# A change to a kernel

A Trainium2 kernel in Tile. Each change is traced through the code before it is run; then its result is given, and at the end why.

## The inputs

From the reference program:

~~~python
D_MODEL = 1024
BATCH = 1
SEQ = 4096
DEPTH = 1
CHUNK = 64
D_MIX = D_MODEL
SB_WIDTH = D_MIX // 2
SB_HEADS = 8
SB_HEAD_DIM = SB_WIDTH // SB_HEADS
SB_QBLOCK = 128
ML_WIDTH = D_MIX - SB_WIDTH
ML_HEADS = 4
ML_HEAD_DIM = ML_WIDTH // ML_HEADS
CONV_K = 4
N_IN = 4 * SB_WIDTH + 5 * ML_WIDTH + 2 * ML_HEADS
EPS = 1e-6
GATE_SCALE = 0.1
kernel_name = "hymba_stickbreaking_mlstm_block"
_drawn_inputs = setup_inputs
def setup_inputs(seed: int = 0) -> dict:
    key = jax.random.key(seed)
    ks = jax.random.split(key, 12)
    x = jax.random.normal(ks[0], (BATCH, SEQ, D_MODEL), jnp.float32)
    norm_g = 1.0 + 0.01 * jax.random.normal(ks[1], (DEPTH, D_MODEL), jnp.float32)
    col_scale = jnp.concatenate([jnp.ones((N_IN - 2 * ML_HEADS,), jnp.float32),
                                 jnp.full((2 * ML_HEADS,), GATE_SCALE, jnp.float32)])
    w_in = jax.random.normal(ks[2], (DEPTH, D_MODEL, N_IN), jnp.float32) * (D_MODEL ** -0.5) * col_scale
    b_igate = 0.1 * jax.random.normal(ks[3], (DEPTH, ML_HEADS), jnp.float32)
    b_fgate = (jnp.linspace(3.0, 6.0, ML_HEADS, dtype=jnp.float32)[None, :]
               + 0.01 * jax.random.normal(ks[4], (DEPTH, ML_HEADS), jnp.float32))
    conv_w = jax.random.normal(ks[5], (DEPTH, CONV_K, 2 * ML_WIDTH), jnp.float32) * (CONV_K ** -0.5)
    conv_b = 0.01 * jax.random.normal(ks[6], (DEPTH, 2 * ML_WIDTH), jnp.float32)
    head_norm_g = 1.0 + 0.01 * jax.random.normal(ks[7], (DEPTH, ML_WIDTH), jnp.float32)
    w_out = jax.random.normal(ks[8], (DEPTH, D_MIX, D_MODEL), jnp.float32) * (D_MIX ** -0.5)
    final_norm_g = 1.0 + 0.01 * jax.random.normal(ks[9], (D_MODEL,), jnp.float32)
    return {"x": x, "norm_g": norm_g, "w_in": w_in, "b_igate": b_igate, "b_fgate": b_fgate,
            "conv_w": conv_w, "conv_b": conv_b, "head_norm_g": head_norm_g,
            "w_out": w_out, "final_norm_g": final_norm_g}
def setup_inputs(seed=0):
    import zlib
    import numpy as np
    out = dict(_drawn_inputs(seed))
    spreads = {}
    factors = {'norm_g': 6.009,
     'b_igate': 200.0,
     'conv_b': 27.427,
     'head_norm_g': 200.0,
     'final_norm_g': 185.208}
    for name, (base, spread) in spreads.items():
        noise = np.random.default_rng([zlib.crc32(name.encode()), seed]).standard_normal(out[name].shape)
        drawn = base * np.exp(spread * noise) if base else spread * noise
        out[name] = __import__('jax').numpy.asarray(drawn.astype(out[name].dtype))
    for name, factor in factors.items():
        out[name] = (out[name] * factor).astype(out[name].dtype)
    return out
~~~

## The kernel

This version passes the check below. Parts that the changes do not touch are left out, as marked.

~~~python
from collections import defaultdict
from contextlib import ExitStack
import concourse.bass as bass
import concourse.tile as tile
from concourse import mybir
from concourse._compat import with_exitstack
from concourse.masks import make_identity
F32 = mybir.dt.float32
F32R = mybir.dt.float32r
F16 = mybir.dt.float16
I32 = mybir.dt.int32
AF = mybir.ActivationFunctionType
# ... lines 13 to 19 left out
NB = SEQ // 512
# ... lines 21 to 29 left out
T_SLOTS = 12
# ... lines 31 to 60 left out
def dense_pass(ctx, tc, x2, norm_g, win_k, wout_k, fn_g, out2, scr_u, scr_m, dram):
    nc = tc.nc
    V, G, A, PE, SP = nc.vector, nc.gpsimd, nc.scalar, nc.tensor, nc.sync
# ... lines 64 to 80 left out
    V.tensor_scalar(out=gk, in0=gp, scalar1=1.0 / SU, scalar2=None, op0=ALU.mult)
# ... lines 82 to 87 left out
    with tc.For_i(0, SB_H, 1) as h:
        for j, c0 in enumerate((C_SBQ, C_SBK, C_SBZ, C_SBV)):
            SP.dma_start(out=w4[:, j], in_=win_k[:, :, bass.ds(h * SB_D + c0, SB_D)])
# ... lines 91 to 110 left out
    G.iota(kpos, pattern=[[1, 512]], base=0, channel_multiplier=0, allow_small_or_imprecise_dtypes=True)
    qp0 = pl.tile([128, 1], F32, name="d_qp0")
    G.iota(qp0, pattern=[[0, 1]], base=0, channel_multiplier=1, allow_small_or_imprecise_dtypes=True)
# ... lines 114 to 127 left out
    with tc.For_i(0, SB_H // 2, 1) as pair:
        for odd in range(2):
# ... lines 130 to 132 left out
            with tc.For_i(0, NT, 1) as qb:
# ... lines 134 to 137 left out
                for kb in range(NB - 1, -1, -1):
                    PE.matmul(zps, qT, kT[:, kb * 512:(kb + 1) * 512], start=True, stop=True)
                    A.activation(out=bb, in_=zps, func=AF.Sigmoid, scale=-(SB_D ** -0.5))
                    A.activation(out=ss, in_=zps, func=AF.Sigmoid, scale=SB_D ** -0.5)
# ... lines 142 to 179 left out
        G.tensor_scalar(out=s1, in0=s1, scalar1=1.0 / DM, scalar2=EPS, op0=ALU.mult, op1=ALU.add)
        G.tensor_tensor(out=s1, in0=s1, in1=mh, op=ALU.pow)
        V.scalar_tensor_tensor(out=xt, in0=xt, scalar=s1, in1=fg, op0=ALU.mult, op1=ALU.mult)
        SP.dma_start(out=out2[bass.ds(i * 128, 128), :], in_=xt)
@with_exitstack
def main_pass(ctx, tc, x2, norm_g, win, win_k, b_ig, b_fg, conv_w, conv_b, hn_g, wout_k, fn_g,
              out2, scr_u, scr_m, scr_w, scr_M, scr_E, flag):
    nc = tc.nc
    V, G, A, PE, SP = nc.vector, nc.gpsimd, nc.scalar, nc.tensor, nc.sync
    const = ctx.enter_context(tc.tile_pool(name="const", bufs=1))
    wp = ctx.enter_context(tc.tile_pool(name="wp", bufs=1))
# ... lines 191 to 195 left out
    def ps_tile(tag, shape):
        nb = {"pj": 2, "zu": 3, "at": 1, "o": 2}[tag]
        return pp.tile(shape, F32, tag=tag, name="ps_" + tag, bufs=nb)
    PH = {"kl0": (2560, 1), "kl1": (2560, 1), "v": (2112, 5), "z": (2048, 4), "yx": (2048, 1),
          "bP": (2048, 2), "sA": (2048, 4), "ATh": (2048, 2), "ATl": (2048, 2), "O": (2048, 1),
# ... lines 201 to 204 left out
    def at(g, phase=None, fn=None):
        if phase is None:
            g, phase = g
        acts[g, phase].append(fn)
# ... lines 209 to 229 left out
    def split(h, l, src, eng_l=None):
        A.activation(out=h, in_=src, func=AF.Copy)
        (eng_l or V).tensor_tensor(out=l, in0=src, in1=h.bitcast(F32), op=ALU.subtract)
# ... lines 233 to 235 left out
    class Prep:
        def __init__(self, sid, pieces=None):
            self.sid, self.pieces = sid, pieces
        def top(self):
            m = sm.tile([128, 24], F32, tag="wm", name="wm")
            n = 0
            for r, _, _, _ in self.pieces:
                V.tensor_reduce(out=m[:, n:n + r.shape[1]], in_=r, op=ALU.max, axis=AX.X, apply_absolute_value=True)
                n += r.shape[1]
            mk = m[:, 0:n].rearrange("p (a k) -> p a k", k=KT)
            V.tensor_tensor(out=mk, in0=mk, in1=CT[:, 64:72].unsqueeze(1).to_broadcast([128, n // KT, KT]), op=ALU.mult)
            mx = sm.tile([128, 1], F32, tag="wx", name="wx")
            V.tensor_reduce(out=mx, in_=m[:, 0:n], op=ALU.max, axis=AX.X, apply_absolute_value=True)
            self.mb = sm.tile([128, 128], F32, tag="wmb", name="wmb")
            V.tensor_copy(out=self.mb, in_=mx[:, 0:1].to_broadcast([128, 128]))
        def scale(self):
            ps = ps_tile("zu", [128, 128])
            PE.transpose(ps, self.mb, idf)
            mx = sm.tile([128, 1], F32, tag="wx", name="wx")
            V.tensor_reduce(out=mx, in_=ps, op=ALU.max, axis=AX.X)
            V.tensor_scalar(out=mx, in0=mx, scalar1=1e-30, scalar2=1.0 / W_TOP, op0=ALU.max, op1=ALU.mult)
            V.reciprocal(out=SC[:, self.sid, 0:1], in_=mx)
            V.tensor_scalar(out=SC[:, self.sid, 1:2], in0=mx, scalar1=1.0 / SU, scalar2=None, op0=ALU.mult)
            self.gs = sm.tile([128, KT], F32, tag="wgs", name="wgs")
            V.tensor_scalar(out=self.gs, in0=CT[:, 64:72], scalar1=SC[:, self.sid, 0:1], scalar2=None, op0=ALU.mult)
        def split(self, engines):
            for (r, k0, h, l), e in zip(self.pieces, engines):
                self.mult(r, k0, e)
                A.activation(out=h, in_=r, func=AF.Copy)
                e.tensor_tensor(out=l, in0=r, in1=h, op=ALU.subtract)
        def mult(self, r, k0, e):
            kk, c = r.shape[1], r.shape[2]
            e.tensor_tensor(out=r, in0=r, in1=self.gs[:, k0:k0 + kk].unsqueeze(2).to_broadcast([128, kk, c]), op=ALU.mult)
        def mults(self):
            for r, k0, _, _ in self.pieces:
                self.mult(r, k0, G)
        def highs(self, dsts):
            self.pieces = [(r, k0) + tuple(d()) for (r, k0, _, _), d in zip(self.pieces, dsts)]
# ... lines 274 to 288 left out
    def w_raw(box, rawap):
# ... lines 290 to 292 left out
        box.append(r)
    def w_move(sid, c0, when, dsts):
        prep = Prep(sid)
        raws = [[] for _ in dsts]
        steps = (lambda: prep.top(), lambda: prep.scale(), lambda: prep.mults(), lambda: prep.highs(dsts), lambda: prep.lows())
        for i in range(len(dsts)):
            at(when[0], fn=lambda i=i: w_raw(raws[i], win_k[:, :, c0 + 128 * i:c0 + 128 * i + 128]))
        def begin():
            prep.pieces = [(r[0], 0, None, None) for r in raws]
        at((when[0][0], "post"), fn=begin)
        for w, fn in zip(when[1:], steps):
            at(w, fn=fn)
    def w_first(sid, dst, c0, tag, eng_l=G):
        pieces = []
        for j in range(2):
            r = ph_tile(tag, [128, 4, 128])
            SP.dma_start(out=r, in_=win_k[:, 4 * j:4 * j + 4, c0:c0 + 128])
            pieces.append((r, 4 * j, dst[:, 0, 4 * j:4 * j + 4, :], dst[:, 1, 4 * j:4 * j + 4, :]))
# ... lines 311 to 325 left out
        (eng_l or V).tensor_tensor(out=u[:, 1], in0=src, in1=u[:, 0], op=ALU.subtract)
        u_store(p)
    def x_in(p):
        t = us[p] = stage()
        SP.dma_start(out=t, in_=x2[p * 128:(p + 1) * 128, :])
    rnorm = {}
    def u_stats(p):
        t = us[p]
        ss = rnorm[p] = sm.tile([128, 1], F32, tag="ss", name="ss")
        ss2 = sm.tile([128, 2], F32, tag="ss2", name="ss2")
        for half in range(2):
            A.activation(out=ph_tile("yx", [128, 512]), in_=t[:, half * 512:(half + 1) * 512], func=AF.Square, scale=DM ** -0.5 / SU,
                         accum_out=ss2[:, half:half + 1])
        G.tensor_scalar(out=ss, in0=ss2[:, 0:1], scalar1=ss2[:, 1:2], scalar2=EPS / SU ** 2, op0=ALU.add, op1=ALU.add)
        G.tensor_tensor(out=ss, in0=ss, in1=mhalf[:, 0:1], op=ALU.pow)
    def u_scale(p):
        t = us[p]
        V.tensor_scalar(out=t, in0=t, scalar1=rnorm.pop(p), scalar2=None, op0=ALU.mult)
    ggrid = []
    def grid_consts():
        one = ph_tile("yx", [128, 32])
        gs = const.tile([128, 4, 32], F32R, name="gs")
        V.tensor_reduce(out=one, in_=idf.rearrange("p (a j) -> p j a", a=4), op=ALU.add, axis=AX.X)
        for a in range(4):
            V.tensor_copy(out=gs[:, a, :], in_=one)
        ggrid.append(gs)
# ... lines 352 to 358 left out
    def grid_stats(p):
        t = us[p].rearrange("p (k b i) -> p k b i", k=KT, b=4)
        ss4 = sm.tile([128, 4], F32, tag="ss4", name="ss4")
        for b in range(4):
            A.activation(out=ph_tile("yx", [128, KT, 32]), in_=t[:, :, b, :], func=AF.Square, scale=DM ** -0.5 / SU,
                         accum_out=ss4[:, b:b + 1])
        sq = gq4[p] = sm.tile([128, 2, 4], F32R, tag="sq", name="sq")
        G.tensor_copy(out=sq[:, 0, :], in_=ss4)
        G.tensor_tensor(out=sq[:, 1, :], in0=ss4, in1=sq[:, 0, :].bitcast(F32), op=ALU.subtract)
    def grid_sum(p):
        ps = ps_tile("zu", [128, 2, 4])
# ... lines 370 to 372 left out
        V.tensor_reduce(out=r4, in_=ps.rearrange("p e b -> p b e"), op=ALU.add, axis=AX.X)
        G.tensor_scalar(out=r4, in0=r4, scalar1=EPS / SU ** 2, scalar2=None, op0=ALU.add)
        G.tensor_tensor(out=r4, in0=r4, in1=mhalf, op=ALU.pow)
# ... lines 376 to 388 left out
    def u_T(p, half):
        t, u = us[p], u_of(p)
        ks = slice(4 * half, 4 * half + 4)
        ps = ps_tile("zu", [128, 4, 128])
# ... lines 393 to 396 left out
        V.tensor_tensor(out=u[:, 1, ks, :], in0=ps, in1=u[:, 0, ks, :], op=ALU.subtract)
# ... lines 398 to 401 left out
    def t_quantum(g, wt, B, finish):
        run(g, "pre")
        ps = ps_tile("pj", [128, 512])
# ... lines 405 to 412 left out
        run(g, "post")
    def n_mm(ps, p, w, c0, n, first, last, passes=None):
# ... lines 415 to 417 left out
        for j, (i, k) in enumerate(order):
            a, b = ops[i]
            PE.matmul(ps[:, c0:c0 + n], u[:, a, k, :], w[:, b, k, 0:n],
                      start=first and j == 0, stop=last and j == len(order) - 1)
    def sb_nat(sw, Q, i):
        ps = ps_tile("pj", [128, 512])
        n_mm(ps, 4 * Q + i, WN[sw], 0, 264 if sw == 0 else 256, True, True)
        fin_v(sw, 4 * Q + i, ps)
# ... lines 426 to 441 left out
    def sb_scales(s):
        for pair in range(2):
            q, k = (inv(WTS[s, f"{n}{pair}"]) for n in "qk")
            for j, f in enumerate((1.0, -1.0)):
                V.tensor_scalar(out=SX[:, s, pair, j:j + 1], in0=q, scalar1=f * SB_D ** -0.5 / S_QKV ** 2, scalar2=k,
                                op0=ALU.mult, op1=ALU.mult)
    def sb_zscales(s):
        for pair in range(2):
            V.tensor_scalar(out=SX[:, s, pair, 2:3], in0=inv(WTS[s, f"z{pair}"]), scalar1=1.0 / (S_QKV * S_A),
                            scalar2=inv(WNS[s]), op0=ALU.mult, op1=ALU.mult)
    def sb_carry(pair):
        G.tensor_copy(out=kh[:, 2 * pair:2 * pair + 2, 0:128], in_=kh[:, 2 * pair:2 * pair + 2, 512:640])
        G.tensor_copy(out=kl[pair][:, :, 0:128], in_=kl[pair][:, :, 512:640])
    def fin_z(sid, key, tag):
        def f(ps):
            t = ph_tile(tag, [128, 512])
            A.activation(out=t, in_=ps, func=AF.Sigmoid, scale=inv(sid))
            if key[0] == "sb":
                c = ph_tile("zc", [128, 512])
                A.activation(out=c, in_=ps, func=AF.Copy, scale=SX[:, key[1] // NB, key[2], 2:3])
# ... lines 462 to 466 left out
    def fin_q(pair):
        def f(ps):
            a, b = 2 * pair, 2 * pair + 1
            lo, hi = slice(0, 64), slice(64, 128)
            A.activation(out=qs[lo, a, :], in_=ps[lo], func=AF.Copy, scale=S_QKV)
            A.activation(out=qs[hi, b, :], in_=ps[hi], func=AF.Copy, scale=S_QKV)
            for d, e, h in ((hi, lo, a), (lo, hi, b)):
# ... lines 474 to 476 left out
    def fin_k(pair):
        def f(ps):
            a, b = 2 * pair, 2 * pair + 1
            lo, hi = slice(0, 64), slice(64, 128)
            for d, e, h in ((lo, hi, a), (hi, lo, b)):
                A.activation(out=kh[d, h, 128:640], in_=ps[d], func=AF.Copy, scale=S_QKV)
                SP.dma_start(out=kh[e, h, 128:640], in_=kh[d, h, 128:640])
            for e, odd, h in ((lo, 0, a), (hi, 1, b)):
# ... lines 485 to 487 left out
    def fin_v(s, p, ps, scale=S_QKV, gate_scale=None):
        t = ph_tile("v", [128, 4, 128], F16)
        src = ps[:, 0:256].rearrange("p (h d) -> p h d", h=4)
        A.activation(out=t[:, :, 0:64], in_=src, func=AF.Copy, scale=scale)
        V.scalar_tensor_tensor(out=t[:, :, 64:128], in0=src, scalar=scale, in1=t[:, :, 0:64],
                               op0=ALU.mult, op1=ALU.subtract)
        vt[p] = t
        if s == 0:
            V.tensor_scalar(out=GR[:, p % NT, :], in0=ps[:, 256:264], scalar1=gate_scale or inv(WNS[s]), scalar2=None, op0=ALU.mult)
    def s1(s, B, u):
        head, half = divmod(u, 2)
        pair, odd = divmod(head, 2)
        z = ps_tile("zu", [128, 2, 256])
# ... lines 501 to 504 left out
        b = ph_tile("bP", [128, 2, 256])
        sg = ph_tile("sA", [128, 2, 256])
        A.activation(out=b, in_=z, func=AF.Sigmoid, scale=SX[:, s, pair, 1:2])
        A.activation(out=sg, in_=z, func=AF.Sigmoid, scale=SX[:, s, pair, 0:1])
# ... lines 509 to 516 left out
        V.tensor_tensor_scan(out=bf, data0=bf, data1=D1[:, ::-1], initial=1.0, op0=ALU.mult, op1=ALU.max)
        G.tensor_tensor(out=sg[:, :, 0:255], in0=sg[:, :, 0:255], in1=b[:, :, 1:256], op=ALU.mult)
# ... lines 519 to 522 left out
    def s2(B, u):
# ... lines 524 to 526 left out
        ps = ps_tile("at", [128, 4, 128])
# ... lines 528 to 533 left out
        h = ph_tile("ATh", [128, 4, 128], F16)
        l = ph_tile("ATl", [128, 4, 128], F16)
        A.activation(out=h[:, i:, :], in_=ps[:, i:, :], func=AF.Copy, scale=S_A)
        V.scalar_tensor_tensor(out=l[:, i:, :], in0=ps[:, i:, :], scalar=S_A, in1=h[:, i:, :], op0=ALU.mult, op1=ALU.subtract)
        ust[B, u] = (h, l)
    otile = {}
    def av(s, head, blocks, first=False):
        o = otile[head]
        for (p, q, t, n) in blocks:
            if p < s * NT:
                continue
            q0 = q * 128
            PE.matmul(o[:, q0:q0 + 128 * n], vt[p][:, head, :], t, start=first, stop=False, skip_group_check=True)
# ... lines 547 to 557 left out
    def s3b(s, B, u):
        head, half = divmod(u, 2)
        if half == 0:
            hl = ust.pop((B, u))
            otile[head] = ps_tile("o", [128, 512])
# ... lines 563 to 572 left out
    def s_flush(B):
        sg = lastd.pop("d")
        ps = ps_tile("at", [128, 4, 128])
        PE.transpose(ps[:, 0, :], sg[:, 1, 128:256], idf)
        h = ph_tile("ATh", [128, 4, 128], F16)
        l = ph_tile("ATl", [128, 4, 128], F16)
        A.activation(out=h[:, 0, :], in_=ps[:, 0, :], func=AF.Copy, scale=S_A)
        V.scalar_tensor_tensor(out=l[:, 0, :], in0=ps[:, 0, :], scalar=S_A, in1=h[:, 0, :], op0=ALU.mult, op1=ALU.subtract)
# ... lines 581 to 584 left out
    def sb_out(s, B, head):
# ... lines 586 to 592 left out
        V.tensor_tensor(out=t[d], in0=o[d], in1=t[d], op=ALU.add)
        if odd:
            z = zs.pop(("sb", B, pair))
# ... lines 596 to 601 left out
    def gate_T(b, which):
        ps = ps_tile("zu", [4, 512])
# ... lines 604 to 613 left out
    def gate_e(b):
        A.activation(out=gt["fa"], in_=gt["fa"], func=AF.Exp, scale=-1.0)
# ... lines 616 to 620 left out
        V.tensor_tensor(out=fm, in0=fm, in1=fa, op=ALU.subtract)
# ... lines 622 to 627 left out
        V.tensor_tensor(out=a, in0=ir, in1=bb, op=ALU.subtract)
# ... lines 629 to 640 left out
        V.tensor_tensor(out=v3(R[0:4]), in0=mp[:, 4 * b:4 * b + 4].unsqueeze(2).to_broadcast([4, 4, 128]), in1=v3(M), op=ALU.subtract)
        V.tensor_tensor(out=v3(R[32:36]), in0=v3(a), in1=v3(M)[:, :, 127:128].to_broadcast([4, 4, 128]), op=ALU.subtract)
        V.scalar_tensor_tensor(out=R[64:68], in0=bb, scalar=-1.0, in1=M, op0=ALU.mult, op1=ALU.subtract)
# ... lines 644 to 647 left out
    def gate_cols(b):
        ps = ps_tile("zu", [128, 4, 128])
# ... lines 650 to 652 left out
        V.tensor_copy(out=COLS[:, 4 * b:4 * b + 4, :, :], in_=src[:, :, 1:4, 0:4])
    ys, mD, mE, mK, mC, mH, mvt = {}, {}, {}, {}, {}, {}, {}
    def fin_conv(sid, s, b, hh, isk):
        grp = (4 if isk else 0) + 2 * s + hh
        hl = halo[:, 2 * hh + isk, :]
        def f(ps):
# ... lines 659 to 663 left out
            A.activation(out=raw[:, 3:515], in_=ps, func=AF.Copy, scale=inv(sid))
            A.activation(out=y, in_=raw[:, 3:515], func=AF.Identity, scale=CT[:, 24 + grp:25 + grp], bias=CT[:, 32 + grp:33 + grp])
# ... lines 666 to 671 left out
    def fin_vo(sw, p, ps):
# ... lines 673 to 675 left out
        A.activation(out=t[:, 0:260].rearrange("p (h e) -> p h e", h=2)[:, :, 0:128],
                     in_=ps[:, 0:256].rearrange("p (h e) -> p h e", h=2), func=AF.Copy, scale=inv(WNS[sw]))
        A.activation(out=t[:, 260:516], in_=ps[:, 256:512], func=AF.Sigmoid, scale=inv(WBS[sw]))
# ... lines 679 to 681 left out
    def ml_load(s, b):
        for hh in range(2):
            h = 2 * s + hh
            mD[hh] = ph_tile("bP", [128, 4, 128])
            mE[hh] = ph_tile("sA", [128, 4, 128])
# ... lines 687 to 693 left out
        V.tensor_tensor(out=D, in0=D, in1=col(b, 2, h).to_broadcast([128, 4, 128]), op=ALU.subtract)
        G.affine_select(out=D, in_=D, pattern=[[0, 4], [1, 128]], base=0, channel_multiplier=-1,
                        compare_op=ALU.is_ge, fill=1e30)
    def ml_exp(hh):
        A.activation(out=mD[hh], in_=mD[hh], func=AF.Exp, scale=-1.0)
    def m1(s, b, hh):
        h = 2 * s + hh
        yq, yk = ys[hh, 0], ys[hh, 1]
        sc = ps_tile("zu", [128, 4, 128])
        kt = ps_tile("at", [128, 4, 128])
# ... lines 704 to 707 left out
        V.tensor_tensor(out=mD[hh], in0=sc, in1=mD[hh], op=ALU.mult)
        kw = ph_tile("ATh", [128, 4, 128])
        V.tensor_tensor(out=kw, in0=kt, in1=col(b, 0, h).to_broadcast([128, 4, 128]), op=ALU.mult)
# ... lines 711 to 713 left out
        V.tensor_copy(out=dec[hh], in_=mE[hh][:, :, 127])
        V.tensor_tensor(out=e, in0=e, in1=ys[hh, 0], op=ALU.mult)
    dec = [const.tile([128, 4], F32, name=f"dec{i}") for i in range(2)]
    def m2(s, b, hh, p0):
# ... lines 718 to 723 left out
        for half, tag in ((0, "o"), (1, "zu")):
            ps = ps_tile(tag, [128, 2, 130])
            for j in range(2):
                c = 2 * half + j
                PE.matmul(ps[:, j, :], mK[hh][:, c, :], vaug(p0 + c, hh), start=True, stop=True)
            for j in range(2):
                c = 2 * half + j
                V.scalar_tensor_tensor(out=C[:, c + 1, :], in0=C[:, c, :], scalar=dec[hh][:, c:c + 1], in1=ps[:, j, :],
                                       op0=ALU.mult, op1=ALU.add)
    def m3(s, b, hh, p0):
        h = 2 * s + hh
        H = ph_tile("ATl", [128, 4, 128])
        dn = sm.tile([128, 4], F32, tag="dn", name="dn")
        bs = sm.tile([128, 4, 6], F32, tag="bs", name="bs")
        mv = sm.tile([128, 4, 2], F32, tag="mv", name="mv")
        qe = mE[hh]
        tiles = []
        for half in range(2):
            ps = ps_tile("zu", [128, 2, 130])
            for j in range(2):
                c = 2 * half + j
                PE.matmul(ps[:, j, :], mD[hh][:, c, :], vaug(p0 + c, hh), start=True, stop=False)
                PE.matmul(ps[:, j, :], qe[:, c, :], mC[hh][:, c, :], start=False, stop=True)
            tiles.append(ps)
            A.activation(out=dn[:, 2 * half:2 * half + 2], in_=ps[:, :, 128], func=AF.Abs)
        V.tensor_tensor(out=dn, in0=dn, in1=COLS[:, 4 * b:4 * b + 4, 1, h], op=ALU.max)
        V.reciprocal(out=dn, in_=dn)
        for c in range(4):
            V.scalar_tensor_tensor(out=H[:, c, :], in0=tiles[c // 2][:, c % 2, 0:128], scalar=dn[:, c:c + 1],
                                   in1=mvt[p0 + c][:, 260 + hh * 128:388 + hh * 128], op0=ALU.mult, op1=ALU.mult)
        for c in range(4):
            V.bn_stats(out=bs[:, c, :], in_=H[:, c, :])
            V.bn_aggr(out=mv[:, c, :], in_=bs[:, c, :])
        rs = sm.tile([128, 4], F32, tag="rs", name="rs")
        G.tensor_scalar(out=rs, in0=mv[:, :, 1], scalar1=EPS, scalar2=None, op0=ALU.add)
        G.tensor_tensor(out=rs, in0=rs, in1=mhalf, op=ALU.pow)
        mH[hh] = (H, mv, rs)
    def m3b(hh):
        H, mv, rs = mH[hh]
        for c in range(4):
            V.tensor_scalar(out=H[:, c, :], in0=H[:, c, :], scalar1=mv[:, c, 0:1], scalar2=rs[:, c:c + 1],
                            op0=ALU.subtract, op1=ALU.mult)
    def m4(s, b, hh):
        h = 2 * s + hh
        H = mH[hh][0]
        ps = ps_tile("at", [128, 4, 128])
        for c in range(4):
            PE.transpose(ps[:, c, :], H[:, c, :], idf)
        z = zs.pop(("ml", hh))
        V.scalar_tensor_tensor(out=z, in0=ps.rearrange("p c l -> p (c l)"), scalar=CT[:, 96 + h:97 + h], in1=z,
                               op0=ALU.mult, op1=ALU.mult)
        mix_store(z, b, 4 + h)
    WT, WN, WB = {}, {}, {}
    WTS, WNS, WBS = {}, {}, {}
    def sb_cols(s):
        return {"z0": C_SBZ + 256 * s, "z1": C_SBZ + 256 * s + 128, "q0": C_SBQ + 256 * s, "q1": C_SBQ + 256 * s + 128,
                "k0": C_SBK + 256 * s, "k1": C_SBK + 256 * s + 128}
    def ml_cols(s):
        return {"z0": C_MZ + 256 * s, "z1": C_MZ + 256 * s + 128, "q0": C_MQ + 256 * s, "q1": C_MQ + 256 * s + 128,
                "k0": C_MK + 256 * s, "k1": C_MK + 256 * s + 128}
    ORD = ["z0", "z1", "q0", "k0", "q1", "k1"]
    ORD2 = ["q0", "k0", "q1", "k1", "z0", "z1"]
    def sb_g(B):
        return SB_SLOTS * B
    def ml_g(B):
        return SB_TOTAL + ML_SLOTS * B
    c_g = SB_TOTAL + ML_TOTAL
    def blk_g(Q):
        return sb_g(Q) if Q < 2 * NB else ml_g(Q - 2 * NB)
    for B in range(2 * NB):
        s = B // NB
        for u in range(8):
            g = sb_g(B) + 5 + u
            at(g, "pre", lambda s=s, B=B, u=u: s1(s, B, u))
            at(g, "mid", lambda B=B, u=u: s1b(B, u))
            at(g + 2, "pre", lambda B=B, u=u: s2(B, u))
            at(g + 3, "pre", lambda s=s, B=B, u=u: s3(s, B, u))
            at(g + 3, "mid", lambda s=s, B=B, u=u: s3b(s, B, u))
        nxt = (B + 1) % NB != 0
        for pair in range(2):
            g = sb_g(B) + 8 + 4 * pair
            if nxt:
# ... lines 806 to 813 stand in the diff
    at(g + 3, "pre", lambda: s_flush2(2 * NB - 1))
    for p in range(4, 128 + 4):
        Q, i = divmod(p, 4)
        gq = blk_g(Q - 1)
        if p < NT:
            if Q == 1:
                at(gq + i, "pre", lambda p=p: x_in(p))
                at(gq + 1 + i, "pre", lambda p=p: (u_stats(p), u_scale(p)))
                gu = gq + i + 3
                at(gu, "pre", lambda p=p: u_T(p, 0))
                at(gu, "mid", lambda p=p: u_T(p, 1))
                at(gu, "post", lambda p=p: u_store(p))
            else:
                gu = gq + 2 * i
                at(gu - 7, "pre", lambda p=p: x_grid(p))
                at(gu - 5, "mid", lambda p=p: grid_stats(p))
                at(gu - 3, "pre", lambda p=p: grid_sum(p))
                at(gu - 2, "mid", lambda p=p: grid_scale(p))
                at(gu - 1, "pre", lambda p=p: grid_T(p))
                at(gu + 1, "pre", lambda p=p: u_split(p, V if p % 2 else G))
        elif p < 128:
            at(gq + 1 + i, "pre", lambda p=p: u_load(p))
    for b in range(NB):
        g = sb_g(NB + b)
        at(g, "pre", lambda b=b: gate_T(b, 0))
        at(g + 1, "pre", lambda b=b: gate_T(b, 1))
        at(g + 2, "mid", lambda b=b: gate_e(b))
        at(g + 4, "pre", lambda b=b: gate_ln(b))
        at(g + 4, "mid", lambda: G.memset(R, 0.0))
        at(g + 5, "pre", lambda b=b: gate_rows(b))
        at(g + 6, "pre", lambda b=b: gate_max(b))
        at(g + 7, "mid", lambda b=b: gate_args(b))
        at(g + 10, "mid", lambda b=b: gate_exp(b))
        at(g + 11, "pre", lambda b=b: gate_cols(b))
    for B in range(2 * NB):
        s, b = divmod(B, NB)
        g = ml_g(B)
        p0 = 4 * (2 * NB + B)
        at(g + 5, "post", lambda s=s, b=b: ml_load(s, b))
        for hh in range(2):
            at(g + 6 + hh, "post", lambda s=s, b=b, hh=hh: ml_prep(s, b, hh))
            at(g + 7 + hh, "mid", lambda hh=hh: ml_exp(hh))
            at(g + 7 + hh, "mid", lambda hh=hh: m_qe(hh))
            at(g + 8 + hh, "post", lambda s=s, b=b, hh=hh: m1(s, b, hh))
            at(g + 10 + hh, "pre", lambda s=s, b=b, hh=hh, p0=p0: m2(s, b, hh, p0))
            at(g + 11 + hh, "mid", lambda s=s, b=b, hh=hh, p0=p0: m3(s, b, hh, p0))
            at(g + 12 + hh, "mid", lambda hh=hh: m3b(hh))
            at(g + 14 + hh, "pre", lambda s=s, b=b, hh=hh: m4(s, b, hh))
    def dst_T(key):
        def f():
            WT[key] = wt_tile()
            return WT[key][:, 0], WT[key][:, 1]
        return f
    def dst_N(store, sw, tag, i):
        def f():
            if sw not in store:
                store[sw] = wn_tile(tag)
            return [store[sw][:, j, :, 128 * i:128 * i + 128] for j in range(2)]
        return f
    for name in ORD:
        WTS[0, name] = new_sid()
    WNS[0] = new_sid()
    def steps(g, *offs):
        return [(g + o, ph) for o, ph in offs]
    for sw in range(1, 4):
        cols = sb_cols(sw) if sw < 2 else ml_cols(sw - 2)
        sb = sw < 3
        for i, name in enumerate(ORD):
            gi = blk_g(NB * sw - 7 + i)
            WTS[sw, name] = new_sid()
            if sb:
                when = steps(gi, (0, "pre"), (1, "pre"), (2, "mid"), (3, "post"), (7, "mid"), (7, "post"))
            else:
                when = steps(gi, (4, "pre"), (5, "mid"), (6, "mid"), (6, "post"), (8, "pre"), (8, "post"))
            w_move(WTS[sw, name], cols[name], when, [dst_T((sw, name))])
        gi = blk_g(NB * sw - 1)
# ... lines 890 to 903 stand in the diff
    def total_top(src, n, top, out_scale, out_back, back):
        ps = ps_tile("zu", [128, 8])
        PE.matmul(ps[:, 0:n], ones, src, start=True, stop=True)
        mx = sm.tile([128, 1], F32, tag="wx", name="wx")
        V.tensor_reduce(out=mx, in_=ps[:, 0:n], op=ALU.max, axis=AX.X)
        V.tensor_scalar(out=mx, in0=mx, scalar1=1e-30, scalar2=1.0 / top, op0=ALU.max, op1=ALU.mult)
        V.reciprocal(out=out_scale, in_=mx)
        V.tensor_scalar(out=out_back, in0=mx, scalar1=back, scalar2=None, op0=ALU.mult)
    def wo_top(i):
        box = []
        def ld():
            r = stage()
            SP.dma_start(out=r, in_=wout_k[:, i, :])
            box.append(r)
        at(g3 + 2 * i, "pre", ld)
        at(g3 + 2 * i + 1, "mid", lambda: V.tensor_reduce(out=wom[:, i:i + 1], in_=box.pop(), op=ALU.max, axis=AX.X,
                                                         apply_absolute_value=True))
    for i in range(KT):
        wo_top(i)
    at(g3 + 17, "pre", lambda: total_top(wom, 8, M_TOP, SO[:, 0:1], SO[:, 1:2], 1.0))
    TW = []
    def tw_alloc():
        for _ in range(3):
            TW.append([wp.tile([128, 4, 512], F16, tag="wT", name="wT", bufs=T_SLOTS) for _ in range(2)])
        t = wp.tile([128, 2, 4, 512], F16, tag="wna", name="wna", bufs=2)
        TW.append([t[:, 0], t[:, 1]])
    at(g3 + 17, "post", tw_alloc)
    def wo_build(j, g):
        w, ops, tmp = [], {}, {}
        def ld():
            for k in (j, 4 + j):
                r = stage()
                SP.dma_start(out=r, in_=wout_k[:, k, :])
                w.append(r)
        def scale(i):
            A.activation(out=w[i], in_=w[i], func=AF.Copy, scale=SO[:, 0:1])
            ops.update({0: w[0][:, 0:512]} if i == 0 else {2: w[1][:, 0:512], 4: w[1][:, 512:1024]})
        def combine(i):
            b11, b12, b21, b22 = w[0][:, 0:512], w[0][:, 512:1024], w[1][:, 0:512], w[1][:, 512:1024]
            t = stage()
            if i == 0:
                t1, t2 = t[:, 0:512], t[:, 512:1024]
                G.tensor_tensor(out=t1, in0=b12, in1=b11, op=ALU.subtract)
                G.tensor_tensor(out=t2, in0=b22, in1=t1, op=ALU.subtract)
                ops.update({1: t1, 3: t2})
            else:
                t3, t4 = t[:, 0:512], t[:, 512:1024]
                G.tensor_tensor(out=t3, in0=b22, in1=b12, op=ALU.subtract)
                G.tensor_tensor(out=t4, in0=b21, in1=ops[3], op=ALU.subtract)
                ops.update({5: t3, 6: t4})
        def parts(o):
            if o < 4:
                return TW[o][0][:, j, :], TW[o][1][:, j, :]
            if o not in tmp:
                if o == 6:
                    tmp[o] = wp.tile([128, 2, 512], F16, tag="kh", name="wo6")
                else:
                    tmp[o] = ph_tile(("O", "zc")[o - 4], [128, 2, 512], F16)
            return tmp[o][:, 0, :], tmp[o][:, 1, :]
        def high(os):
            for o in os:
                A.activation(out=parts(o)[0], in_=ops[o], func=AF.Copy)
        def low(os):
            for o in os:
                h, l = parts(o)
                G.tensor_tensor(out=l, in0=ops[o], in1=h, op=ALU.subtract)
        def put():
            for o in (4, 5, 6):
                SP.dma_start(out=scr_w[o - 4, :, :, j, :], in_=tmp[o])
        at(g, "pre", ld)
        at(g + 3, "pre", lambda: scale(0))
        at(g + 4, "pre", lambda: scale(1))
        at(g + 5, "post", lambda: combine(0))
        at(g + 6, "mid", lambda: combine(1))
        at(g + 5, "mid", lambda: high((0, 2, 4)))
        at(g + 7, "pre", lambda: high((1, 3)))
        at(g + 7, "mid", lambda: high((5, 6)))
        for o, gw in (((0, 2), (6, "post")), ((4, 1), (7, "mid")), ((3, 5), (8, "pre")), ((6,), (8, "mid"))):
            at(g + gw[0], gw[1], lambda o=o: low(o))
        at(g + 10, "pre", put)
    for j in range(4):
        wo_build(j, g3 + 20 + ML_SLOTS * j)
    def tw_load(o):
# ... lines 987 to 989 left out
        TW.append(t)
# ... lines 991 to 1004 left out
    def m_load(p):
        mt[p] = []
        for i in (2 * p, 2 * p + 1):
# ... lines 1008 to 1012 left out
            for j in range(2):
                t = ph_tile("zv"[p % 2], [128, 4, 128])
                SP.dma_start(out=t, in_=scr_m[i, :, 4 * j:4 * j + 4, :])
                mt[p].append(t)
# ... lines 1017 to 1026 left out
    def m_scale(p, js):
        for j in js:
            A.activation(out=mt[p][j], in_=mt[p][j], func=AF.Copy, scale=un[p][:, 4:5])
    def m_combine(p):
# ... lines 1031 to 1034 left out
        else:
            s1, s3, s2, s4 = (ph_tile("sA", [128, 4, 128]) for _ in range(4))
        G.tensor_tensor(out=s1, in0=a21, in1=a22, op=ALU.add)
        G.tensor_tensor(out=s2, in0=s1, in1=a11, op=ALU.subtract)
        G.tensor_tensor(out=s4, in0=a12, in1=s2, op=ALU.subtract)
        G.tensor_tensor(out=s3, in0=a11, in1=a21, op=ALU.subtract)
# ... lines 1041 to 1058 left out
        V.scalar_tensor_tensor(out=t, in0=ps, scalar=un[p][:, 5:6], in1=t, op0=ALU.mult, op1=ALU.add)
    def c_square(p, i, half):
# ... lines 1061 to 1063 left out
        A.activation(out=ph_tile("kl0", [128, 512]), in_=xt[t][:, half * 512:(half + 1) * 512], func=AF.Square, scale=DM ** -0.5,
# ... lines 1065 to 1068 left out
    def c_step(p, o):
        if o == 0:
            cps[p] = [ps_tile(tag, [128, 512]) for tag in ("pj", "o", "zu")]
# ... lines 1072 to 1096 left out
        G.tensor_scalar(out=ss, in0=ss2[:, 0:1], scalar1=ss2[:, 1:2], scalar2=EPS, op0=ALU.add, op1=ALU.add)
        G.tensor_tensor(out=ss, in0=ss, in1=mhalf[:, 0:1], op=ALU.pow)
# ... lines 1099 to 1103 left out
            V.scalar_tensor_tensor(out=hsl, in0=hsl, scalar=ss, in1=fng[half], op0=ALU.mult, op1=ALU.mult)
            if i == NT - 1:
                SP.dma_start(out=out2[i * 128:(i + 1) * 128, half * 512:(half + 1) * 512], in_=hsl)
        if i < NT - 1:
            SP.dma_start(out=out2[i * 128:(i + 1) * 128, :], in_=t)
    seq = []
    for p in range(NP):
        seq += [(p, 0), (p - 1, 6)] if p else [(p, 0)]
        seq += [(p, o) for o in ((1, 2, 3, 4, 5) if p < NP - 1 else (1, 3, 2, 5, 4, 6))]
    where = {po: n for n, po in enumerate(seq)}
    def atp(t, fn):
        at(c_g + t // 2, "mid" if t % 2 else "pre", fn)
    for p in range(NP):
        t0 = where[p, 0]
        for i in (2 * p, 2 * p + 1):
            atp(t0 - 5, lambda i=i: x_load(i))
        atp(t0 - 15, lambda p=p: m_load(p))
        atp(t0 - 12, lambda p=p: m_top(p, (0, 1)))
        atp(t0 - 10, lambda p=p: m_top(p, (2, 3)))
        atp(t0 - 8, lambda p=p: m_bound(p))
        atp(t0 - 7, lambda p=p: m_scale(p, (2, 3)))
        atp(t0 - 6, lambda p=p: m_scale(p, (0, 1)))
        atp(t0 - 6, lambda p=p: m_combine(p))
        atp(t0 - 5, lambda p=p: m_high(p, (0, 2, 6)))
        atp(t0 - 3, lambda p=p: m_high(p, (1, 3)))
        atp(t0 - 2, lambda p=p: m_high(p, (4, 5)))
        atp(t0 - 2, lambda p=p: m_low(p, (0, 1)))
        atp(t0 - 1, lambda p=p: m_low(p, (2, 3)))
        atp(t0, lambda p=p: m_low(p, (4, 5, 6)))
        n = where[p, 4] + 1 if p == NP - 1 else where[p, 5] + 1
        atp(n, lambda p=p: c_norm(2 * p))
        atp(n + 1, lambda p=p: c_out(2 * p))
        n = where[p, 6] + 1
        atp(n, lambda p=p: c_norm(2 * p + 1))
        atp(n + 1, lambda p=p: c_out(2 * p + 1))
    with tc.manual_schedule():
        x_in(0)
        crow = ph_tile("O", [128, 3, 128])
        A.dma_start(out=crow[0:8, 0, :], in_=norm_g[0].rearrange("(g p) -> g p", p=128))
        G.memset(mhalf, -0.5)
        A.activation(out=mp[:, 0:1], in_=mhalf[0:4, 0:1], func=AF.Square)
        make_identity(nc, idf)
        pn = WN[0] = wn_tile("wna")
        for name in ORD:
            WT[0, name] = wt_tile()
        vraw = wp.tile([128, KT, 264], F32, tag="wna", name="vraw", bufs=2)
        for j in range(2):
            SP.dma_start(out=vraw[:, 4 * j:4 * j + 4, 0:256], in_=win_k[:, 4 * j:4 * j + 4, C_SBV:C_SBV + 256])
        SP.dma_start(out=vraw[:, :, 256:264], in_=win_k[:, :, C_G:C_G + 8])
        x_in(1)
        pv = Prep(WNS[0], [])
        V.memset(acc, 0.0)
        G.memset(D1, 0.0)
        G.memset(ones, 1.0)
        G.memset(D1[:, 255:256], 1.0)
        V.memset(mp[:, 0:1], 0.0)
        V.memset(R, 0.0)
        def consts(j, n, c):
            ps = ps_tile("zu", [128, 128])
            PE.transpose(ps[:, 0:n], crow[0:n, j, :], idf[0:n, 0:n])
            V.tensor_copy(out=CT[:, c:c + n], in_=ps[:, 0:n])
        def wfill(name, tag):
            return w_first(WTS[0, name], WT[0, name], sb_cols(0)[name], tag)
        u32 = {}
        def u_first(p):
            t, u = us.pop(p), u_of(p)
            u32[p] = wt_tile().rearrange("p a k t -> p (a k t)").bitcast(F32).rearrange("p (k t) -> p k t", k=KT)
            for half in range(2):
                ks = slice(4 * half, 4 * half + 4)
                ps = ps_tile("zu", [128, 4, 128])
                for k in range(4):
                    c = (4 * half + k) * 128
                    PE.transpose(ps[:, k, :], t[:, c:c + 128], idf)
                if half:
                    A.activation(out=u32[p][:, ks, :], in_=ps, func=AF.Copy)
                else:
                    V.tensor_copy(out=u32[p][:, ks, :], in_=ps)
        def u_parts(p, eng):
            u = u_of(p)
            A.activation(out=u[:, 0], in_=u32[p], func=AF.Copy)
# ... lines 1184 to 1191 stand in the diff
            fin_v(0, p, vps.pop(p), SV[:, 0:1], 1.0 / SU)
        def v_top():
            m = sm.tile([128, 24], F32, tag="wm", name="wm")
            V.tensor_reduce(out=m[:, 0:KT], in_=vraw, op=ALU.max, axis=AX.X, apply_absolute_value=True)
            mx = sm.tile([128, 1], F32, tag="wx", name="wx")
            V.tensor_reduce(out=mx, in_=m[:, 0:KT], op=ALU.max, axis=AX.X)
            pv.mb = sm.tile([128, 128], F32, tag="wmb", name="wmb")
            V.tensor_copy(out=pv.mb, in_=mx[:, 0:1].to_broadcast([128, 128]))
        def v_scale():
            pv.scale()
            V.tensor_scalar(out=SV, in0=SC[:, WNS[0], 0:1], scalar1=S_QKV, scalar2=None, op0=ALU.mult)
        def gk(k0):
            return CT[:, 64 + k0:68 + k0].unsqueeze(2).to_broadcast([128, 4, 264])
        warm = ps_tile("o", [128, 512])
        for i in range(WARM):
            PE.matmul(warm[:, 0:128], idf, idf, start=True, stop=True)
# ... lines 1208 to 1253 stand in the diff
        sb_zero(0)
        sb_zero(1)
        SP.dma_start(out=crow[0:32, 1, :], in_=conv_w[0].rearrange("t (g p) -> (t g) p", p=128))
        SP.dma_start(out=crow[32:40, 1, :], in_=conv_b[0].rearrange("(g p) -> g p", p=128))
# ... lines 1258 to 1275 stand in the diff
        at(10, "post", lambda: G.tensor_tensor(out=pn[:, 1], in0=vraw, in1=pn[:, 0], op=ALU.subtract))
        def const_rest():
            consts(1, 40, 0)
            consts(2, 4, 96)
            grid_consts()
            kc = CT[:, 0:40].rearrange("p (t g) -> p t g", t=5)[:, :, 4:8]
            V.tensor_scalar(out=kc, in0=kc, scalar1=128.0 ** -0.5, scalar2=None, op0=ALU.mult)
        at(4, "mid", const_rest)
        for Q in range(4 * NB):
            g = blk_g(Q)
            sw = Q // NB
            b = Q % NB
            if sw < 2:
                sid = {name: WTS[sw, name] for name in ORD}
                fin = {"z0": fin_z(sid["z0"], ("sb", Q, 0), "z"), "z1": fin_z(sid["z1"], ("sb", Q, 1), "z"),
                       "q0": fin_q(0), "q1": fin_q(1), "k0": fin_k(0), "k1": fin_k(1)}
                order = ORD if Q else ORD2
            else:
                s = sw - 2
                sid = {name: WTS[sw, name] for name in ORD}
                fin = {"z0": fin_z(sid["z0"], ("ml", 0), "zml"), "z1": fin_z(sid["z1"], ("ml", 1), "zml"),
                       "q0": fin_conv(sid["q0"], s, b, 0, 0), "k0": fin_conv(sid["k0"], s, b, 0, 1),
                       "q1": fin_conv(sid["q1"], s, b, 1, 0), "k1": fin_conv(sid["k1"], s, b, 1, 1)}
                order = ORD if Q == 2 * NB else ORD2
            for i, name in enumerate(order):
                t_quantum(g + (i if Q else 2 + i), WT[sw, name], Q, fin[name])
            if Q == 0:
                continue
            if sw < 2:
                for i in range(4):
                    gi = g + 6 + i // 2
                    run(gi, "pre" if i % 2 == 0 else "mid")
                    sb_nat(sw, Q, i)
                    if i % 2:
                        run(gi, "post")
            else:
                for i in range(4):
                    gi = g + 6 + i
                    run(gi, "pre")
                    ps = ps_tile("pj", [128, 512])
                    n_mm(ps, 4 * Q + i, WN[sw], 0, 256, True, True)
                    run(gi, "mid")
                    n_mm(ps, 4 * Q + i, WB[sw], 256, 256, True, True)
                    fin_vo(sw, 4 * Q + i, ps)
                    run(gi, "post")
        at(c_g + 2, "post", load_fng)
        def flag_max(src, dst, n):
            pt = ps_tile("zu", [n, src.shape[0]])
            PE.transpose(pt, src, idf[0:src.shape[0], 0:src.shape[0]])
            V.tensor_reduce(out=dst, in_=pt, op=ALU.max, axis=AX.X)
        at(c_g + 8, "mid", lambda: flag_max(acc, accT, 2))
        at(c_g + 9, "mid", lambda: flag_max(accT, flag, 1))
        for n, (p, o) in enumerate(seq):
            run(c_g + n // 2, "mid" if n % 2 else "pre")
            c_step(p, o)
            if n % 2:
                run(c_g + n // 2, "post")
        for g in range(c_g + len(seq) // 2, c_g + len(seq) // 2 + 4):
            for phase in ("pre", "mid", "post"):
                run(g, phase)
        assert not acts, list(acts)[:10]
_INS = ["x", "norm_g", "w_in", "b_igate", "b_fgate", "conv_w", "conv_b", "head_norm_g", "w_out", "final_norm_g"]
_OUTS = [((1, 4096, 1024), "float32")]
def kernel(**inputs):
    import numpy as _np
    import concourse.bacc as _bacc
    import concourse.tile as _tile
    from concourse import mybir as _mybir
    from concourse.bass_utils import run_bass_kernel_spmd as _run
    nc = _bacc.Bacc("TRN2", target_bir_lowering=False, num_devices=1)
    arrays, args = {}, []
    for name in _INS:
        a = _np.ascontiguousarray(inputs[name])
        arrays[f"in_{name}_dram"] = a
        args.append(nc.dram_tensor(f"in_{name}_dram", a.shape, _mybir.dt.from_np(a.dtype), kind="ExternalInput").ap())
    for i, (shape, dtype) in enumerate(_OUTS):
        dt = _mybir.dt.from_np(_np.dtype(dtype))
        args.append(nc.dram_tensor(f"out_{i}_dram", shape, dt, kind="ExternalOutput").ap())
    with _tile.TileContext(nc) as tc:
        hymba_kernel(tc, *args)
# ... lines 1356 to 1358 left out
~~~

## The check

Each version is built for the chip and then run in the instruction-level simulator with its race detector on. The run must end, and the outputs must be finite and agree with the reference within bounds. A version can fail by a data race, a semaphore race, a deadlock, NaN or inf, wrong values, a read of memory that it has not written, or a refusal by the build. The simulator fills memory that was never written with NaN and refuses most reads of bytes that still belong to an earlier tile. Tile gives a tile its slot at its first write; tiles of one tag take their slots in the order in which the code first writes them, while other ready work may be reordered; a deadlock over slots is found when the kernel is built. The race detector takes semaphore waits and drains, with what follows from them, as order. Queue order serves between TensorE's matmuls and transposes, except in the row-tile case below; on another engine it does not order a compute instruction's write after an earlier compute instruction's read, whatever the distance. It also counts as data races, when nothing orders them, two engines on one PSUM bank and 32-partition quadrant, reads included; two matmuls from different row tiles of one tiling mode into one bank and quadrant; and two Pool instructions in which different Q7 cores both read or both write the same 16 partitions, the cores being counted from each operand's start partition. A wait on an engine's compute instruction covers its earlier compute instructions. Most reads of SBUF or PSUM bytes last written under another tensor's name are refused, padding included.

## Change 1, to the kernel above

~~~diff
--- before.py
+++ after.py
@@ -806,8 +806,7 @@
                 at(g, "mid", lambda pair=pair: sb_carry(pair))
             elif B + 1 < 2 * NB:
                 at(g, "mid", lambda pair=pair: sb_zero(pair))
-    at(sb_g(0) + 4, "pre", lambda: sb_scales(0))
-    at(sb_g(0) + 5, "post", lambda: sb_zscales(0))
+    at(sb_g(0) + 4, "mid", lambda: sb_scales(0))
     at(sb_g(NB) - 1, "post", lambda: (sb_scales(1), sb_zscales(1)))
     g = sb_g(2 * NB) + 5
     at(g + 1, "mid", lambda: s_flush(2 * NB - 1))
@@ -890,14 +889,18 @@
         nx = gi + (SB_SLOTS if sb else ML_SLOTS)
         c0 = C_SBV + 256 * sw if sw < 2 else C_MV + 256 * (sw - 2)
         WNS[sw] = new_sid()
-        w_move(WNS[sw], c0, steps(gi, (-1, "pre"), (1, "pre"), (2, "mid"), (2, "post"), (4, "mid"), (4, "post")),
+        when = ((-1, "pre"), (1, "pre"), (2, "mid"), (2, "post"), (4, "mid"), (4, "post"))
+        if not sb:
+            when = ((3, "pre"), (5, "mid"), (6, "mid"), (6, "post"), (8, "pre"), (8, "post"))
+        w_move(WNS[sw], c0, steps(gi, *when),
                [dst_N(WN, sw, "wna", i) for i in range(2)])
         if sw > 1:
             c0 = C_MO + 256 * (sw - 2)
             WBS[sw] = new_sid()
-            hi = (4, "mid") if sw == 2 else (2, "pre")
-            lo = (4, "post") if sw == 2 else (2, "mid")
-            w_move(WBS[sw], c0, steps(nx, (-2, "pre"), (-1, "mid"), (0, "mid"), (0, "post"), hi, lo),
+            when = ((-2, "pre"), (-1, "mid"), (0, "mid"), (0, "post"), (4, "mid"), (4, "post"))
+            if not sb:
+                when = ((-3, "pre"), (-1, "pre"), (-1, "post"), (0, "pre"), (4, "pre"), (4, "mid"))
+            w_move(WBS[sw], c0, steps(nx, *when),
                    [dst_N(WB, sw, "wnb", i) for i in range(2)])
     gl = ml_g(2 * NB - 1)
     g3 = ml_g(NB)
@@ -1184,8 +1187,8 @@
             eng.tensor_tensor(out=u[:, 1], in0=u32[p], in1=u[:, 0], op=ALU.subtract)
             u_store(p)
         vps = {}
-        def v_mm(p):
-            ps = vps[p] = ps_tile("pj", [128, 512])
+        def v_mm(p, tag):
+            ps = vps[p] = ps_tile(tag, [128, 512])
             for k in range(KT):
                 PE.matmul(ps[:, 0:264], u32[p][:, k, :], vraw[:, k, :], start=(k == 0), stop=(k == KT - 1))
         def v_fin(p):
@@ -1208,46 +1211,43 @@
         u_stats(0)
         u_scale(0)
         consts(0, KT, 64)
-        u_first(0)
-        u_stats(1)
-        x_in(2)
-        qk = [wfill("q0", "ATh")]
-        x_in(3)
-        qk += [wfill("k0", "ATl"), wfill("q1", "bP"), wfill("k1", "sA")]
         V.tensor_tensor(out=vraw[:, 0:4], in0=vraw[:, 0:4], in1=gk(0), op=ALU.mult)
         G.tensor_tensor(out=vraw[:, 4:8], in0=vraw[:, 4:8], in1=gk(4), op=ALU.mult)
+        u_first(0)
+        x_in(2)
+        x_in(3)
+        qk = [wfill("q0", "ATh"), wfill("k0", "ATl"), wfill("q1", "bP"), wfill("k1", "sA")]
+        u_stats(1)
         u_scale(1)
-        v_mm(0)
+        v_mm(0, "pj")
+        u_stats(2)
         u_first(1)
+        u_scale(2)
         v_top()
-        u_stats(2)
-        v_mm(1)
+        v_mm(1, "pj")
+        u_stats(3)
+        u_first(2)
+        u_scale(3)
         v_scale()
+        v_mm(2, "o")
         v_fin(0)
-        u_scale(2)
-        u_first(2)
-        u_stats(3)
+        u_first(3)
+        qk[0].top()
         v_fin(1)
-        qk[0].top()
+        u_parts(0, G)
+        u_parts(1, G)
         run(0, "pre")
-        v_mm(2)
+        v_mm(3, "o")
         run(0, "mid")
         run(0, "post")
+        qk[0].scale()
+        qk[0].split([V, V])
+        v_fin(2)
+        u_parts(2, V)
+        u_parts(3, G)
+        qk[1].top()
+        v_fin(3)
         run(1, "pre")
-        qk[0].scale()
-        u_scale(3)
-        u_first(3)
-        qk[0].split([G, V])
-        u_parts(0, V)
-        u_parts(1, V)
-        v_fin(2)
-        qk[1].top()
-        v_mm(3)
-        qk[1].scale()
-        qk[1].split([G, V])
-        u_parts(2, V)
-        v_fin(3)
-        u_parts(3, V)
         run(1, "mid")
         run(1, "post")
         sb_alloc()
@@ -1258,18 +1258,21 @@
         SP.dma_start(out=crow[0:4, 2, :], in_=hn_g[0].rearrange("(g p) -> g p", p=128))
         SP.dma_start(out=gb[:, 0:1], in_=b_ig.rearrange("o h -> h o"))
         SP.dma_start(out=gb[:, 1:2], in_=b_fg.rearrange("o h -> h o"))
-        qk[2].top()
-        at(2, "mid", qk[2].scale)
-        at(2, "mid", lambda: qk[2].split([G, V]))
-        at(2, "post", qk[3].top)
-        at(3, "mid", qk[3].scale)
-        at(3, "mid", lambda: qk[3].split([G, V]))
+        at(2, "mid", qk[1].scale)
+        at(2, "mid", lambda: qk[1].split([V, V]))
+        at(2, "mid", qk[2].top)
+        at(3, "mid", qk[2].scale)
+        at(3, "mid", lambda: qk[2].split([G, V]))
+        at(3, "mid", qk[3].top)
+        at(4, "pre", qk[3].scale)
+        at(4, "pre", lambda: qk[3].split([G, V]))
         for i, name in enumerate(("z0", "z1")):
             box = []
-            at(2, "pre", lambda i=i, name=name, box=box: box.append(wfill(name, ("ATh", "ATl")[i])))
-            at(3 + i, "post" if i == 0 else "pre", lambda box=box: box[0].top())
-            at(4 + i, "mid", lambda box=box: box[0].scale())
-            at(4 + i, "mid", lambda box=box: box[0].split([G, V]))
+            at(2, "post", lambda i=i, name=name, box=box: box.append(wfill(name, ("ATh", "ATl")[i])))
+            at(4 + i, "mid" if i == 0 else "pre", lambda box=box: box[0].top())
+            at(5 + i, "pre", lambda box=box: box[0].scale())
+            at(5 + i, "pre", lambda box=box: box[0].split([G, V]))
+        at(6, "pre", lambda: sb_zscales(0))
         vs = vraw.rearrange("p k c -> p (k c)")
         at(8, "mid", lambda: G.tensor_scalar(out=vs, in0=vs, scalar1=SC[:, WNS[0], 0:1], scalar2=None, op0=ALU.mult))
         at(10, "pre", lambda: A.activation(out=pn[:, 0], in_=vraw, func=AF.Copy))
~~~

### Trace

1. The diff, hunk by hunk.
 - Hunk 1: `sb_scales(0)` moves from (4,"pre") to (4,"mid"). `sb_zscales(0)` leaves (5,"post"). Touches `SX`, `SC`.
 - Hunk 2: for sw=3 only (`sb` is `sw < 3`), the six times of the `WN` move and of the `WB` move change. Touches raw tiles, tags wm, wx, wmb, wgs, and wna, wnb.
 - Hunk 3: `v_mm(p, tag)` takes its PSUM tag.
 - Hunk 4: the prologue is reordered. `v_mm(2)` and `v_mm(3)` use "o", and splits and parts change engine.
 - Hunk 5: q/k preps move over slots 2 to 4, z fills to (2,"post"), z preps to 4 to 6, and `sb_zscales(0)` to (6,"pre").

2. Slot counts. SB blocks have six `t_quantum` slots plus `g + 6 + i // 2`, so 8. ML blocks have six plus `g + 6 + i`, so 10. Every slot from 2 on runs pre, mid and post. In Q=0 the order is ORD2 at slots 2 + i: q0 at 2, k0 at 3, q1 at 4, k1 at 5, z0 at 6, z1 at 7.

3. Hunk 1: does any reader of `SX` run before its writer? `sb_scales(0)` reads `inv` of q0, k0, q1, k1, written by `Prep.scale` into `SC[:, sid, 1:2]`. Their scales run in the prologue, (2,"mid"), (3,"mid") and (4,"pre"). (4,"mid") comes after all four. The first reader is `s1` at `sb_g(0) + 5`, "pre", which is later. This closes.

4. `sb_zscales(0)` at (6,"pre") reads z0 (scaled at (5,"pre")), z1 (scaled at (6,"pre")) and `inv(WNS[0])` from `v_scale`. Within (6,"pre") the z1 scale is appended inside the loop and `at(6, "pre", lambda: sb_zscales(0))` after it, so list order is right. The reader is `fin_z` of z0, the finish of slot 6, which follows `run(g, "pre")`. Closed.

5. Weights against their quanta. q0 is split in the prologue and read at slot 2. k0: (2,"mid"), read at 3. q1: (3,"mid"), read at 4. k1: (4,"pre"), read at 5. z0: (5,"pre"), read at 6. z1: (6,"pre"), read at 7. Each split comes before its quantum.

6. Single-buffer suspicion on wmb and wgs: do two preps overlap between `top` and `scale`? The sequence is v_top, v_scale, q0 top, q0 scale, q0 split, k0 top; then (2,"mid") k0 scale, k0 split, q1 top; (3,"mid") q1 scale, split, k1 top; (4,"pre") k1 scale, split; (4,"mid") z0 top. In (5,"pre") the i=0 pass appends z0 scale and split, and the i=1 pass then appends z1 top; (6,"pre") has z1 scale and split. One mb and one gs live at a time, so even one buffer would serve.

7. Ph tags in the start. z0 takes ATh (2 slots), whose two q0 pieces are consumed by the prologue split. z1 takes ATl at (2,"post"), after the k0 split at (2,"mid"); at the old (2,"pre") this would have preceded that split, so the move matches. `s1` at slot 5 takes bP and sA, and the q1 pieces in bP end at (3,"mid") and the k1 pieces in sA at (4,"pre"). `s2` at slot 7 wants ATh and ATl, and their z pieces end at (5,"pre") and (6,"pre"). All releases come earlier in code.

8. Hunk 4, PSUM. `ps_tile` gives pj 2, zu 3, at 1, o 2: eight banks. `v_mm(0)` and `v_mm(1)` fill both pj slots. `v_mm(2, "o")` comes before `v_fin(0)`, and takes the second o slot, since `warm` had the first. `v_mm(3, "o")` reuses warm's slot; warm's matmuls are earlier TensorE work with no reader, and TensorE completes in program order. `v_fin(2)` and `v_fin(3)` drain before s3b first writes an o tile at slot 8. Each group opens with `start=(k == 0)` in its own bank over columns 0:264, and `fin_v` reads 0:256 and 256:264 only. No unwritten column is read.

9. Does `v_fin` precede `SV`? `v_scale()` stands before `v_fin(0)`. Does `v_mm(0)` see scaled `vraw`? Both `gk` multiplies now stand before `u_first(0)`, after `consts(0, KT, 64)` writes CT 64:72. `v_top` also follows them. Closed.

10. Order for each p: u_stats(1), u_scale(1), u_first(1); u_stats(2), u_scale(2), u_first(2); u_stats(3), u_scale(3), u_first(3). `u_stats(2)` is issued before `u_first(1)` but works on another stage tile, and `rnorm` holds one live ss at a time. `v_mm(p)` always follows `u_first(p)`. `u_parts(p)` follows `u_first(p)` and precedes slot 2. u32 is only read by both.

11. wT slots: 4 u32 tiles plus 6 WT tiles make 10 of `T_SLOTS = 12`. The sw=1 tiles begin at blk_g(1) + 7 = 15, after u32 is released. Stage: tiles 1, 2, 3 are live after `u_first(0)`; `x_in(4)` at (0,"pre") now finds all four popped. The new order eases this.

12. Engines: `split([V, V])` and `u_parts(0, G)` are SBUF-to-SBUF elementwise operations on 128 partitions from 0. GpSimd touches no PSUM here, as the Trainium skill's PSUM page requires. Pool operands begin at partition 0, so each Q7 core keeps its own 16 partitions.

13. Hunk 2, WN of sw=3: gi = ml_g(7). Load gi+3, top gi+5 mid, scale gi+6 mid, mults gi+6 post, highs gi+8 pre, lows gi+8 post. `begin` at (gi+3,"post") precedes top. First read is nx+6 with nx = gi+10. wna has two slots: WN[3] takes WN[1]'s, unused since block 15, while WN[2] is read to gi+9. Fine.

14. WB of sw=3: load nx-3, begin (nx-3,"post"), top nx-1 pre, scale nx-1 post, mults nx pre, highs nx+4 pre, lows nx+4 mid. Read at (nx+6) after `run(gi, "mid")`. WB[2]'s last read is gi+9, before nx+4, so one wnb slot suffices. gs and mb: WN uses end at gi+6 post, WB top is at gi+9 pre. No overlap. For sw=2 `sb` is true and the new tuple equals the old hi and lo.

15. Raw tiles: could four at once exceed the ring? WB loads at nx-3 = gi+7 while WN's two raws live to gi+8 post, so four are live. Earlier the WN raws ended at gi+4 and WB began at gi+8. If the ring held three, the load would wait on subtractions issued later. `w_raw`'s allocation is left out. A raw is 4 KiB, as a `stage()` tile is, and `wo_build` holds four stage tiles (two `w`, two `t`) from g+6 to g+8. If raws come from that ring, four fit. If they have a ring of their own, the old peak visible is three (z/k raw plus two WN at slot 7), and this cannot be settled from the printed lines.

16. Into block 24: WB's two raws now live to nx+4 mid beside one `wo_top` tile (loaded at g3+2i, read by g3+2i+1 mid). Three live, below the four of step 15.

17. Weighing. Every moved producer still precedes its consumer, and PSUM and ph slots are released earlier in code than they are needed. The riskiest new access is the load of WB[3]'s raws at gi+7 over the live WN raws. The nearest closing line is `t = stage()` in `combine`, which needs four stage tiles already. No other fault is found, so a pass is forecast.

Verdict before the run: it passes the check (chance of passing: 82 in 100).

### Result

The version passed the check. It also gave the right result on a Trainium2 chip.

## Why change 1 passed

A near version read memory that it had not written, or went out of bounds:

~~~text
RuntimeError: Attempt to read data for sbuf tensor SC_87 (id: 7) accessed memory that's uninitialized
~~~

From that version to this one:

~~~diff
--- before.py
+++ after.py
@@ -807,5 +807,5 @@
             elif B + 1 < 2 * NB:
                 at(g, "mid", lambda pair=pair: sb_zero(pair))
-    at(sb_g(0) + 4, "pre", lambda: sb_scales(0))
+    at(sb_g(0) + 4, "mid", lambda: sb_scales(0))
     at(sb_g(NB) - 1, "post", lambda: (sb_scales(1), sb_zscales(1)))
     g = sb_g(2 * NB) + 5
~~~

The place most easily broken is the read of `SC` in `sb_scales(0)`. For pair 1 it takes `inv(WTS[s, f"{n}{pair}"])` of q1 and k1, and k1's pair in `SC` is written only by `qk[3].scale`. The change moves that scale from `at(3, "mid", qk[3].scale)` to `at(4, "pre", qk[3].scale)`. The near version kept `at(sb_g(0) + 4, "pre", lambda: sb_scales(0))`, which lands in the same slot and phase. `at` does `acts[g, phase].append(fn)`, and the `sb_scales` call is registered far above the prologue's `at` calls. In list order it therefore ran first, before k1's entry existed. Its run stopped with a read of uninitialized memory in `SC_87`. The message names the tensor but not the column, so k1 is likely from the code, the other three scales coming earlier.

The passing version has `at(sb_g(0) + 4, "mid", lambda: sb_scales(0))`, which is after the whole "pre" list of slot 4 and before the first reader, `s1` at `sb_g(0) + 5`, "pre". The kernel before the change was protected by k1's scale at (3,"mid"). The rule comes from the code and the message: Tile orders a read after writes that the code issued earlier, and code that issues the read first finds unwritten bytes.

The trace in hindsight. The forecast was right. Step 3 decided it: "(4,"mid") comes after all four" is exactly what the near version lacked. It did not note that (4,"pre") would have failed, though step 4 used the same list-order argument for `sb_zscales(0)`.

Step 15 is false in "holds four stage tiles (two `w`, two `t`) from g+6 to g+8". `w[0]` is last read by `low((0, 2))` at (g+6,"post") and `w[1]` by the low of 4 at (g+7,"mid"), so four are live only from (g+6,"mid") to (g+6,"post").

Steps 15 and 17 rested on the left-out allocation in `w_raw`; the pass settles that four raws cause no deadlock. Step 17 ranked this above the `SC` read.

To carry over. When a change delays a producer into the slot and phase of a consumer registered earlier in the code, check the append order within that phase's list, and check that the consumer's new phase still precedes its own readers.
